# A change to a kernel

A Trainium2 kernel in raw Bass for eight cores. Each change is traced through the code before it is run; then its result is given, and at the end why.

## The inputs

From the reference program:

~~~python
D_MODEL = 1024
BATCH = 1
SEQ = 4096
DEPTH = 1
GRID_W = 64
CTX_LEN = 256
D_MIX = D_MODEL
D_A = D_MIX // 2
D_B = D_MIX - D_A
CHUNK = 128
SGU_GROUPS = 4
SGU_CH = D_A // SGU_GROUPS
NA_HEAD_DIM = 64
NA_HEADS = D_B // NA_HEAD_DIM
WIN_R = 8
WIN_C = 16
D_IN = 3 * D_A + 4 * D_B
BRANCH_WIDTHS = (D_A, D_A, D_A, D_B, D_B, D_B, D_B)
SPLIT_POINTS = tuple(int(s) for s in np.cumsum(BRANCH_WIDTHS)[:-1])
KV_START = 3 * D_A + D_B
KV_END = 3 * D_A + 3 * D_B
EPS = 1e-6
NEG_INF = -1e30
kernel_name = "hybrid_sgu_natten_prefix_block"
_drawn_inputs = setup_inputs
def setup_inputs(seed: int = 0) -> dict:
    key = jax.random.key(seed)
    ks = jax.random.split(key, 16)
    f32 = jnp.float32
    nrm = lambda k, shape: jax.random.normal(k, shape, dtype=f32)
    return {
        "x": nrm(ks[0], (BATCH, SEQ, D_MODEL)),
        "c": nrm(ks[1], (BATCH, D_MODEL)),
        "ctx": nrm(ks[2], (BATCH, CTX_LEN, D_MODEL)),
        "c_ctx": nrm(ks[3], (D_MODEL,)),
        "w_ada": nrm(ks[4], (DEPTH, D_MODEL, 3 * D_MODEL)) * (0.5 * D_MODEL ** -0.5),
        "b_ada": nrm(ks[5], (DEPTH, 3 * D_MODEL)) * 0.02,
        "norm_g": 1.0 + 0.02 * nrm(ks[6], (DEPTH, D_MODEL)),
        "w_in": nrm(ks[7], (DEPTH, D_MODEL, D_IN)) * D_MODEL ** -0.5,
        "sgu_norm_g": 1.0 + 0.02 * nrm(ks[8], (DEPTH, D_A)),
        "w_spatial": nrm(ks[9], (DEPTH, SGU_GROUPS, CHUNK, CHUNK)) * CHUNK ** -0.5,
        "b_spatial": nrm(ks[10], (DEPTH, SGU_GROUPS, CHUNK)) * 0.02,
        "q_norm_g": 1.0 + 0.02 * nrm(ks[11], (DEPTH, NA_HEAD_DIM)),
        "k_norm_g": 1.0 + 0.02 * nrm(ks[12], (DEPTH, NA_HEAD_DIM)),
        "rpb": nrm(ks[13], (DEPTH, NA_HEADS, 2 * WIN_R - 1, 2 * WIN_C - 1)) * 0.02,
        "w_out": nrm(ks[14], (DEPTH, D_MIX, D_MODEL)) * D_MIX ** -0.5,
    }
def setup_inputs(seed=0):
    import zlib
    import numpy as np
    out = dict(_drawn_inputs(seed))
    spreads = {}
    factors = {'ctx': 5.773,
     'b_ada': 6.379,
     'norm_g': 8.0,
     'sgu_norm_g': 8.0,
     'b_spatial': 8.0,
     'q_norm_g': 8.0,
     'k_norm_g': 8.0,
     'rpb': 8.0}
    for name, (base, spread) in spreads.items():
        noise = np.random.default_rng([zlib.crc32(name.encode()), seed]).standard_normal(out[name].shape)
        drawn = base * np.exp(spread * noise) if base else spread * noise
        out[name] = __import__('jax').numpy.asarray(drawn.astype(out[name].dtype))
    for name, factor in factors.items():
        out[name] = (out[name] * factor).astype(out[name].dtype)
    return out
~~~

## The kernel

This version passes the check below. Parts that the changes do not touch are left out, as marked.

~~~python
from contextlib import ExitStack
import numpy as np
import concourse.bass as bass
from concourse import mybir
F32 = mybir.dt.float32
F32R = mybir.dt.float32r
ACT = mybir.ActivationFunctionType
ALU = mybir.AluOpType
AX = mybir.AxisListType
CORES = 8
P = 128
D = 1024
KT = D // P
SEQ, CTX = 4096, 256
DA = 512
GROUPS = 4
H, DH = 8, 64
GW = 64
ROWS = SEQ // GW // CORES
OWN = ROWS * GW
OT = OWN // P
WR, WC = 8, 16
RPR, RPC = 2 * WR - 1, 2 * WC - 1
SLOTS = 2 * ROWS
LT = SLOTS * GW // P
TILES = LT + CTX // P
GR, HC = 4, 32
NG = OWN // P
KR, KC = GR + WR - 1, HC + WC // 2
LAT = KR * KC
KEYS = LAT + CTX
CR = 3
CHUNKS = [(r * KC, min(CR, KR - r) * KC) for r in range(0, KR, CR)] + [(LAT, P), (LAT + P, P)]
LC = len(CHUNKS) - 2
TR = KR + GR - 1
TPAD = HC - WC // 2
TW = RPC + 2 * TPAD + 1
ITEMS = NG * H
EPS = 1e-6
MASKED = 1e30
HIGHEST = 3.0e38
FIRST = OT
# ... lines 43 to 49 stand in the diff
SRING = 4
PARTS = ((0, 0), (0, 1), (1, 0))
V_STORES = 4
NKV, NIN, NW = 2 * KT, 7 * KT, 9 * KT
# ... lines 54 to 61 stand in the diff
B_SCORE = (2, 0)
# ... lines 63 to 68 stand in the diff
def k_bank(t):
    return FIRST_K[t] if t < FIRST else (7 if t % 2 else 5)
# ... lines 71 to 74 left out
    return late.index((t, job)) if (t, job) in late else t - 1 if job == "k" else None
def turn_bank(t):
    return B_TURN[(t + 1) % 3]
def build_program(nc):
# ... lines 79 to 85 left out
    wmod_d = inp("w_mod", [KT, P, 2 * D])
# ... lines 87 to 95 left out
    table_d = nc.dram_tensor("bias_tables", [NG, HC, H * TR, KC], F32, kind="Internal").ap()
    es = ExitStack()
    def sb(name, shape, dt=F32, stack=es):
        return stack.enter_context(nc.sbuf_tensor(name, shape, dt))
    def overlay(name, *stages):
        made, most = [], 0
        for stage in stages:
            with ExitStack() as here:
                made.append([sb(n, s, dt, here) for n, s, dt in stage])
            most = max(most, sum(int(np.prod(s[1:])) for _, s, _ in stage))
        sb(name, [P, most])
        return made
    def sem(name):
        return es.enter_context(nc.semaphore(name))
    ident = sb("ident", [P, P])
# ... lines 111 to 113 left out
    cond_tanh, pick = sb("cond_tanh", [P, 2 * KT]), sb("pick", [P, 2])
    gq = sb("gq_scaled", [P, 1])
    a_col, b_col = (sb(n, [P, 2, KT]) for n in ("a_col", "b_col"))
    minus_half, ones = sb("minus_half", [P, 16]), sb("ones", [P, 2])
# ... lines 118 to 121 left out
    bias, mask = [sb(f"bias{i}", [P, KEYS]) for i in range(BRING)], [sb(f"mask{i}", [P, LAT]) for i in range(2)]
    w_a = sb("w_a", [P, KT, 2, DA], F32R)
    raw = [sb(f"w_raw{i}", [P, DA]) for i in range(RAW)]
# ... lines 125 to 145 stand in the diff
        [("x_cols", [P, KT, P], F32), ("hf0", [P, GROUPS * P], F32), ("hf1", [P, GROUPS * P], F32)]
        + [(n, [P, KT, P], F32R) for n in ("s_hi0", "s_hi1", "s_lo0", "s_lo1")]
        + [("v_sb0", [P, DA], F32), ("v_sb1", [P, DA], F32)],
        [("spread_pad", [P, OT * DA], F32), ("gate_cond", [P, D], F32), ("gate_tanh", [P, D], F32),
         ("branch_pad", [P, 2 * OWN], F32), ("w_gate0", [P, D], F32), ("w_gate1", [P, D], F32)],
# ... lines 151 to 169 stand in the diff
    gate_cond_in = sem("gate_cond_in")
    x_in = [sem(f"x_in{i}") for i in range(2)]
    x_first_in = [sem(f"x_first_in{i}") for i in range(KT // 2)]
    wmod_in = [sem(f"w_mod_in{i}") for i in range(3)]
    raw_in = [sem(f"w_raw_in{i}") for i in range(RAW)]
# ... lines 175 to 178 left out
    bias_in = [sem(f"bias_in{i}") for i in range(BRING)]
# ... lines 180 to 183 left out
        sem(n) for n in ("consts_ready", "cond_tanhed", "cond_cleared", "cond_made", "picked", "pick_made"))
    mods_summed, mods_taken, mods_turned, cols_made = (
        sem(n) for n in ("mods_summed", "mods_taken", "mods_turned", "cols_made"))
# ... lines 187 to 195 stand in the diff
    squared, summed, meaned, rooted, qk_normed = (sem("qk_squared"), sem("qk_summed"), sem("qk_meaned"),
                                                  sem("qk_rooted"), sem("qk_normed"))
# ... lines 198 to 204 left out
    branch_used = sem("branch_used")
    ga_done, ga_tanhed, ga_silued, outa_made, outa_rounded = (
        sem("ga_done"), sem("ga_tanhed"), sem("ga_silued"), sem("outa_made"), sem("outa_rounded"))
    gate_tanhed, gate_cond_ready, gate_used, gate_summed, gate_spread, gate_made = (
        sem(n) for n in ("gate_tanhed", "gate_cond_ready", "gate_used", "gate_summed",
                         "gate_spread", "gate_made"))
# ... lines 211 to 226 left out
    def split_count(n):
# ... lines 228 to 234 stand in the diff
        ks = slice(4 * half, 4 * half + 4)
        return s_hi[t % 2][:, ks], s_lo[t % 2][:, ks]
    def three_products(bank, left, right, first, last):
        nc.tensor.matmul(bank, left[0], right[0], start=first, stop=False)
        nc.tensor.matmul(bank, left[0], right[1], start=False, stop=False)
        return nc.tensor.matmul(bank, left[1], right[0], start=False, stop=last)
    def key_places(t):
        at = SLOT_OF[t] * GW if t < LT else SLOTS * GW + (t - LT) * P
        hi, lo = (k_T[:, part, :, at:at + P] for part in range(2))
        return banks[:, turn_bank(t)].rearrange("p (h c) -> p h c", h=H // 2), hi, lo
    def query_piece(t, row):
        groups, at = slice(t // 2 * 2, t // 2 * 2 + 2), slice(2 * (t % 2) + row, P, GR)
        src = banks[:, TOK_BANKS[t]].rearrange("p (h r b c) -> p h r b c", h=H // 2, r=2, b=2)[:, :, row]
        return src, *(q[:, part, :, groups, at] for part in range(2))
    def group_tokens(ap, g):
        rg, half = divmod(g, 2)
        rows = ap[:, :, rg * GR * GW:(rg + 1) * GR * GW].rearrange("p a (r c) -> p a r c", c=GW)
        return rows[:, :, :, half * HC:(half + 1) * HC]
    with es, nc.Block() as block:
        @block.sync
        def _(sp):
            def load_x(t):
                if t >= FIRST + 2:
                    sp.wait_ge(x_squared, t - FIRST - 1)
                sp.dma_start(x_place(t)[:], x_d[t]).then_inc(x_arrived(t)[0], 16)
            def load_first(i):
                sp.dma_start(x_T[:, 2 * i:2 * i + 2].rearrange("p k c -> p (k c)"), x_first_d[i]
                             ).then_inc(x_first_in[i], 16)
            def load_columns(t):
                if t > FIRST:
                    sp.wait_ge(h_made, h_seq(t, 0))
# ... lines 266 to 273 stand in the diff
                sp.dma_start(raw[n % RAW][:], w_d[n]).then_inc(raw_in[n % RAW], 16)
            def store_v(t):
                sp.wait_ge(v_copied, t + 1)
                for half in range(2):
# ... lines 278 to 292 stand in the diff
            load_x(FIRST + 2)
# ... lines 294 to 296 left out
            for t in range(LATE, TILES):
# ... lines 298 to 303 left out
                if t - LATE < NG:
                    g = t - LATE
                    at = g // 2 * (H * TR * TW) + TPAD + WC - 1 - g % 2 * (WC // 2)
# ... lines 307 to 317 left out
            for b in range(2):
                sp.wait_ge(v_out[b], V_STORES * 16 * LT // 2)
            def load_gate(k):
                if k >= 2:
                    sp.wait_ge(gate_used, k - 1)
                sp.dma_start(w_gate[k % 2][:], wgate_d[k]).then_inc(wgate_in[k % 2], 16)
            def load_values(g, j):
                if g == 0 and j == 0:
# ... lines 326 to 332 stand in the diff
                rows = slice(GR * rg + CR * j, GR * rg + min(CR * (j + 1), KR))
                sp.dma_start(v_win[g % 2][j][0:CHUNKS[j][1], :], v_d[half, rows].rearrange("r c d -> (r c) d")
                             ).then_inc(vwin_in[g % 2][j], 16)
            def load_bias(t):
                if t >= BRING:
                    sp.wait_ge(added, t - BRING + 1)
                g, h = divmod(t, H)
                rows = bass.AP(table_d.tensor, (g * HC * H * TR + h * TR + GR - 1) * KC,
# ... lines 341 to 352 left out
            for n in range(NKV + KT, NIN):
# ... lines 354 to 356 left out
                if n == first_u:
                    sp.wait_ge(table_out, 16 * NG)
# ... lines 359 to 362 left out
                if n == first_u + BRING + 2:
                    load_mask(1)
                if n >= NIN - LC:
# ... lines 366 to 384 stand in the diff
            for n in range(NIN + KT + RAW, NW):
                load_w(n)
            for r in range(2 * OT):
                i, half = divmod(r, 2)
                sp.wait_ge(result_ready, r + 1)
# ... lines 390 to 394 left out
        def _(pool):
# ... lines 396 to 425 left out
            def split_w(n):
                pool.wait_ge(w_hi, n + 1)
                w = w_slot(n)
                nc.gpsimd.tensor_tensor(w[:, 1, :], raw[n % RAW][:], w[:, 0, :].bitcast(F32), ALU.subtract
                                        ).then_inc(w_split_pool, 1)
# ... lines 431 to 438 left out
            def mask_bias(t):
                g, b = t // H, t % BRING
                pool.wait_ge(bias_in[b], 16 * (t // BRING + 1))
# ... lines 442 to 455 stand in the diff
            def spread_rstd(t):
# ... lines 457 to 461 left out
            def tile_product(t, bank, weights, k):
                rows = slice(t * P, (t + 1) * P) if t < OT else slice(0, P)
# ... lines 464 to 466 left out
            def turn_heads(i, bank):
                pe.wait_ge(qk_normed, i + 1)
                for k in range(H // 2):
                    at = slice(k * P, (k + 1) * P)
                    last = nc.tensor.transpose(banks[:, bank, at], qkn[i % 2][:, at], ident[:])
                last.then_inc(turned, 1)
            def turn_keys(t):
# ... lines 474 to 478 left out
                    pe.wait_ge(turned_split, t - 2)
# ... lines 480 to 509 stand in the diff
            for t in range(FIRST):
                last = nc.tensor.transpose(banks[:, B_FIRST, t * P:(t + 1) * P],
# ... lines 512 to 530 stand in the diff
                pe.wait_ge(qk_normed, t - 1 if t >= FIRST + 2 else FIRST_K.index(k_bank(t)) + 1)
                for k in range(KT):
                    last = tile_product(t, k_bank(t), w_a, k)
# ... lines 534 to 609 left out
            def score(u):
                g, pair = divmod(u, PAIRS)
                rg, half = divmod(g, 2)
                if u:
                    pe.wait_ge(added, 2 * u)
                else:
                    pe.wait_ge(ua_gelued, GROUPS)
                    pe.wait_ge(turned_split, TILES + OT)
                    pe.wait_ge(gate_made, 1)
                latent = [k_T[:, part, pair, 0:SLOTS * GW].rearrange("p (r c) -> p r c", c=GW)[
                    :, GR * rg:GR * rg + KR, half * TPAD:half * TPAD + KC] for part in range(2)]
                context = [k_T[:, part, pair, SLOTS * GW:] for part in range(2)]
                for keys, first, size in ((latent, -LAT, LAT), (context, 0, CTX)):
                    for q_part, k_part in PARTS:
                        for parity in range(2):
                            rows = slice(parity * DH, (parity + 1) * DH)
                            at = B_SCORE[parity] * DA + DA + first
                            last = nc.tensor.matmul(bank_pairs[:, at:at + size], q[rows, q_part, pair, g, :],
                                                    keys[k_part][rows], start=(q_part + k_part == 0), stop=(q_part == 1))
                last.then_inc(scored, 1)
            def turn_probs(t):
                pe.wait_ge(exped, t + 1)
                if t == 0:
                    pe.wait_ge(ga_silued, 2)
                else:
                    pe.wait_ge(p_copied_a, t)
                    pe.wait_ge(p_copied_d, t)
                for j, (first, n) in enumerate(CHUNKS):
                    at = B_PT * DA + j * P
                    last = nc.tensor.transpose(bank_pairs[0:n, at:at + P], scores[t % SRING][:, first:first + n], ident[:])
                last.then_inc(p_turned, 1)
# ... lines 641 to 671 left out
            def out_products(i, half, second):
                rows = slice(i * P, (i + 1) * P)
# ... lines 674 to 685 left out
            def between_gates(step):
                if step == 2:
# ... lines 688 to 698 stand in the diff
                if u % PAIRS == 0:
                    turn_denominators(u // PAIRS - 1)
            turn_probs(ITEMS - 2)
            pe.wait_ge(added, ITEMS)
            pe.wait_ge(branch_used, 2 * GROUPS)
# ... lines 704 to 723 left out
        def _(act):
            def round_w(n):
                act.wait_ge(raw_in[n % RAW], 16 * (n // RAW + 1))
                if n >= NKV + KT:
                    before, k = divmod(n - NKV - KT, KT)
                    if k < KT - 1 or n >= NIN + KT:
                        act.wait_ge(w_used, (KT - 1) * before + k + 1)
                    else:
                        act.wait_ge((q_done, gb_done, va_done, ua_done, ga_done)[before], GROUPS)
                elif n >= NKV:
                    act.wait_ge(k_done, TILES)
                nc.scalar.activation(w_slot(n)[:, 0, :], raw[n % RAW][:], ACT.Copy).then_inc(w_hi, 1)
# ... lines 736 to 741 left out
            def take_mods(j):
# ... lines 743 to 758 stand in the diff
                act.wait_ge(cols_made, j + 1)
                nc.scalar.activation(act_hi[:, j, 0:FIRST * P], x_T[:, j], ACT.Identity, scale=a_col[:, 0, j:j + 1],
                                     bias=b_col[:, 0, j:j + 1]).then_inc(h_rounded, 1)
            def round_h(t, half):
# ... lines 763 to 766 left out
                for k in range(4):
                    j, at = 4 * half + k, slice(k * P, (k + 1) * P)
# ... lines 769 to 781 left out
            def copy_v(t):
# ... lines 783 to 785 left out
                nc.scalar.activation(v_sb[t % 2][:] if t < LT else v_ctx[:, t - LT, :], banks[:, v_bank(t)],
                                     ACT.Copy).then_inc(v_copied, 1)
            def round_keys(t):
                act.wait_ge(turned, t + 1)
                src, hi, _ = key_places(t)
                nc.scalar.activation(hi, src, ACT.Identity, scale=cols[:, C_GK:C_GK + 1]).then_inc(turned_hi, 1)
            def round_queries(t):
                act.wait_ge(turned, TILES + t + 1)
                for row in range(2):
# ... lines 795 to 813 stand in the diff
            square_heads(1)
# ... lines 815 to 889 left out
            def exp_item(t):
                act.wait_ge(added, t + 1)
                g, h = divmod(t, H)
                if g >= 2 and h == 0:
                    act.wait_ge(recip_ready, g - 1)
                s = t % SRING
                nc.scalar.activation(scores[s][:], scores[s][:], ACT.Exp, scale=-1.0,
                                     bias=least[:, s:s + 1], accum_out=den[:, g % 2, h:h + 1]
# ... lines 898 to 906 stand in the diff
                                     banks[0:rows, B_PT].rearrange("p (j c) -> p j c", j=LC), ACT.Copy
                                     ).then_inc(p_copied_a, 1)
            def tanh_gate(c):
                act.wait_ge(ga_done, c + 1)
                act.wait_ge(branch_used, c + 1)
                nc.scalar.activation(branch[c][:], banks[:, TOK_BANKS[c]], ACT.Tanh, scale=0.5
                                     ).then_inc(ga_tanhed, 1)
            def round_outa(c):
# ... lines 915 to 934 stand in the diff
                    nc.scalar.activation(group_tokens(act_hi[:, 4:8], g), group_tokens(sg_T[:], g), ACT.Copy
                                         ).then_inc(outb_rounded, 1)
            act.wait_ge(outb_made, NG)
# ... lines 938 to 942 left out
        def _(dve):
            def split_w(n):
                dve.wait_ge(w_hi, n + 1)
                w = w_slot(n)
                nc.vector.tensor_tensor(w[:, 1, :], raw[n % RAW][:], w[:, 0, :].bitcast(F32), ALU.subtract
                                        ).then_inc(w_split, 1)
# ... lines 949 to 991 left out
            def split_keys(t):
                src, hi, lo = key_places(t)
                dve.wait_ge(turned_hi, t + 1)
                nc.vector.scalar_tensor_tensor(
                    out=lo, in0=src, scalar=cols[:, C_GK:C_GK + 1], in1=hi.bitcast(F32),
                    op0=ALU.mult, op1=ALU.subtract).then_inc(turned_split, 1)
            def split_queries(t):
                dve.wait_ge(turned_hi, TILES + t + 1)
                for row in range(2):
                    src, hi, lo = query_piece(t, row)
                    for b in range(2):
                        last = nc.vector.scalar_tensor_tensor(
                            out=lo[:, :, b], in0=src[:, :, b], scalar=gq[:], in1=hi[:, :, b].bitcast(F32),
# ... lines 1005 to 1027 stand in the diff
                nc.vector.tensor_scalar(hf[j % 2][:], x_T[:, j], a_col[:, 0, j:j + 1], b_col[:, 0, j:j + 1],
                                        ALU.mult, ALU.add).then_inc(h_made, 1)
                dve.wait_ge(h_made, j + 1)
# ... lines 1031 to 1036 stand in the diff
            nc.vector.scalar_tensor_tensor(out=cond_st[:, :, 0:2].rearrange("p k c -> p c k"), in0=halves(cond_tanh[:]),
                                           scalar=1.0, in1=halves(cols[:, C_COND:C_COND + 2 * KT]), op0=ALU.add,
                                           op1=ALU.mult).then_inc(cond_made, 1)
# ... lines 1040 to 1043 left out
            nc.vector.tensor_scalar(pick[:], pick[:], 0.5, None, ALU.mult).then_inc(pick_made, 1)
            dve.wait_ge(cols_in, 16)
# ... lines 1046 to 1065 stand in the diff
            mean_x(FIRST)
            mean_x(FIRST + 1)
# ... lines 1068 to 1188 left out
            def add_bias(t):
                dve.wait_ge(scored, t // 2 + 1)
                dve.wait_ge(bias_ready, t + 1)
                if t == 0:
                    dve.wait_ge(bias_cleared, BRING)
                if t >= SRING:
                    dve.wait_ge(p_turned, t - SRING + 1)
                at, s = B_SCORE[t % 2] * DA + DA - LAT, t % SRING
                nc.vector.tensor_tensor_reduce(
                    out=scores[s][:], in0=bank_pairs[:, at:at + KEYS], in1=bias[t % BRING][:], scale=1.0,
                    scalar=HIGHEST, op0=ALU.add, op1=ALU.min, accum_out=least[:, s:s + 1]
# ... lines 1200 to 1208 stand in the diff
                                      ).then_inc(p_copied_d, 1)
            def silu_gate(c):
                dve.wait_ge(ga_tanhed, c + 1)
                nc.vector.scalar_tensor_tensor(out=branch[c][:], in0=branch[c][:], scalar=1.0,
                                               in1=banks[:, TOK_BANKS[c]], op0=ALU.add, op1=ALU.mult
                                               ).then_inc(ga_silued, 1)
            def split_outa(c):
# ... lines 1216 to 1231 stand in the diff
                    dve.wait_ge(recip_turned, g)
# ... lines 1233 to 1243 left out
            def gate_outputs(g):
# ... lines 1245 to 1247 left out
                nc.vector.tensor_tensor(out, by_group(B_O[g % 2]), out, ALU.mult).then_inc(outb_made, 1)
            def split_outputs(g):
                dve.wait_ge(outb_rounded, g + 1)
# ... lines 1251 to 1264 stand in the diff
                    gate_outputs(t // H - 1)
# ... lines 1266 to 1273 left out
            for r in range(2 * OT):
                i, half = divmod(r, 2)
                at = slice(half * DA, (half + 1) * DA)
# ... lines 1277 to 1289 left out
    rows = SEQ // GW
# ... lines 1291 to 1317 left out
    both = lambda v: np.tile(f(v)[0], 2)[:, None]
# ... lines 1319 to 1322 left out
    w_mod = f(w_ada)[0][:, :2 * D].reshape(KT, P, 2, KT, P).transpose(3, 1, 0, 2, 4).reshape(KT, P, 2 * D)
# ... lines 1324 to 1327 left out
    weights = np.concatenate([np.stack([k_b, v_b], axis=1).reshape(2 * KT, P, DA), q_b, g_b, v_a, u_a, g_a, out])
# ... lines 1329 to 1336 left out
    for core in range(CORES):
        slots = [SLOT_OF[t] + r for t in range(LT) for r in range(2)]
        tiles = x2[[grid_row(core, s) for s in slots]].reshape(LT, P, D)
        rows = np.concatenate([tiles, ctx2])
# ... lines 1341 to 1352 left out
~~~

## The check

Each version is built for the chip and then run in the instruction-level simulator with its race detector on. The run must end, and the outputs must be finite and agree with the reference within bounds. A version can fail by a data race, a semaphore race, a deadlock, NaN or inf, wrong values, a read of memory that it has not written, or a refusal by the build. The simulator fills memory that was never written with NaN and refuses most reads of bytes that still belong to an earlier tile.

## Change 1, to the kernel above

~~~diff
--- before.py
+++ after.py
@@ -43,7 +43,7 @@
 LATE = FIRST - 1
 RAW = 4
 EARLY_SUMS = 2
-LATE_WEIGHTS = 7
+RAMP = 6
 BRING = 4
 PAIRS = 8 // 2
 PRING = 4
@@ -54,8 +54,9 @@
 C_NORM, C_SHIFT, C_SCALE, C_GATE, C_COND, C_GQ, C_GK, NCOL = (*(i * KT for i in range(5)), 6 * KT, 6 * KT + 1, 6 * KT + 2)
 SLOT_OF = [GR + 2 * i for i in range(OT)] + [0, 2, GR + ROWS, GR + ROWS + 2]
 B_MOD, QUADS = 4, 4
-B_SUMS, B_FIRST = (0, 1, 2, 3), 5
+B_SUMS, B_FIRST = (0, 1, 2, 3), 3
 B_RSTD = 4
+WARM_UP, WARM_ON = 36, 8
 B_TURN = (1, 2, 3)
 FIRST_K, FIRST_V = (7, 5, 0, 1), (6, 2, 3)
 COL_BANKS, TOK_BANKS = (0, 1, 2, 3), (4, 5, 6, 7)
@@ -63,6 +64,8 @@
 B_PT, B_O = 4, (6, 7)
 B_OUT = ((2, 3), (0, 1), (4, 5), (6, 7))
 HALF = KT // 2
+GROUPED = ((0,), (1,), (2, 3), (4, 5), (6, 7))
+SUM_AT = {0: 1, 1: 1, 3: 0, 5: 0}
 STEPS = [[(k, c) for c in range(4)] for k in range(HALF)] + [[(k, c) for k in range(HALF, KT)] for c in range(4)]
 QUERY_TURNS = {0: (0, 1), 1: (2,), 3: (3,)}
 POOL_SPLITS = range(NKV + 2 * KT, NKV + 3 * KT)
@@ -125,21 +128,22 @@
     act_hi, act_lo = sb("act_hi", [P, KT, OWN], F32R), sb("act_lo", [P, KT, OWN], F32R)
     v_ctx = sb("v_ctx", [P, CTX // P, DA])
     gate_bc = sb("gate_bc", [P, D])
-    (*w_mod, x_T), (k_T,) = overlay(
-        "at_keys", [(f"w_mod{i}", [P, KT, 2 * P], F32) for i in range(3)] + [("x_T", [P, KT, FIRST * P], F32)],
+    (w_mod, x_T), (k_T,) = overlay(
+        "at_keys", [("mod_blocks", [P, 3, KT, 2 * P], F32), ("x_T", [P, KT, FIRST * P], F32)],
         [("k_T", [P, 2, H // 2, SLOTS * GW + CTX], F32R)])
-    (w_b,), (q, *more_scores), out_bufs = overlay(
+    (w_b,), (q, *more), out_bufs = overlay(
         "at_queries", [("w_b", [P, KT, 2, DA], F32R)],
-        [("q", [P, 2, H // 2, NG, P], F32R)] + [(f"scores{i}", [P, KEYS], F32) for i in range(2, SRING)],
+        [("q", [P, 2, H // 2, NG, P], F32R)] + [(f"scores{i}", [P, KEYS], F32) for i in range(2, SRING)]
+        + [(f"p_T{i}", [P, len(CHUNKS), P], F32) for i in range(2)],
         [(f"x_res{i}", [P, D], F32) for i in range(OT)] + [(f"result{i}", [P, DA], F32) for i in range(4)])
     x_res, result = out_bufs[:OT], out_bufs[OT:]
     x_t, (sg_T,) = overlay("at_silu", [(f"x_t{i}", [P, D], F32) for i in range(2)],
                            [("silu_gT", [P, GROUPS, OWN], F32)])
     (cond_st, *mod_part), (qkn0, qkn1, _, squares), at_scores = overlay(
-        "at_scores", [("cond_st", [P, KT, P // QUADS], F32)] + [(f"mod_part{i}", [P, 2 * P], F32) for i in range(2)],
+        "at_scores", [("cond_st", [P, KT, P // QUADS], F32)] + [(f"mod_part{i}", [P, 4 * P], F32) for i in range(2)],
         [("qkn0", [P, DA], F32), ("qkn1", [P, DA], F32), ("context_pad", [P, D], F32), ("squares", [P, DA], F32)],
         [(f"scores{i}", [P, KEYS], F32) for i in range(2)])
-    qkn, scores = (qkn0, qkn1), (*at_scores, *more_scores)
+    qkn, scores = (qkn0, qkn1), (*at_scores, *more[:2])
     (_, squares_T, rstd_bc), streaming, spreading, gating, attending = overlay(
         "at_stream",
         [("first_pad", [P, 2 * D], F32), ("squares_T", [P, KT, FIRST * P], F32), ("rstd_bc", [P, FIRST * P], F32)],
@@ -151,19 +155,18 @@
         [("v_gate", [P, OT, DA], F32), ("mixed", [P, GROUPS, OWN], F32)]
         + [(f"branch{c}", [P, OWN], F32) for c in range(GROUPS)],
         [(f"v_win{i}", [P, DA], F32) for i in range(LC)]
-        + [("p_T0", [P, len(CHUNKS), P], F32), ("p_T1", [P, len(CHUNKS), P], F32)]
         + [(f"v_win{LC + i}", [P, DA], F32) for i in range(LC)]
-        + [("stream_pad", [P, DA], F32), ("rden", [P, DA], F32)])
+        + [("stream_pad", [P, GROUPS * OWN], F32), ("rden", [P, DA], F32)])
     x_cols, hf0, hf1, s_hi0, s_hi1, s_lo0, s_lo1, v_sb0, v_sb1 = streaming
     hf, s_hi, s_lo, v_sb = (hf0, hf1), (s_hi0, s_hi1), (s_lo0, s_lo1), (v_sb0, v_sb1)
     gate_cond, gate_tanh, w_gate = spreading[1], spreading[2], spreading[4:6]
     v_gate, mixed, branch = gating[0], gating[1], gating[2:]
-    p_T, v_win, rden = attending[LC:LC + 2], (attending[:LC], attending[LC + 2:LC + 2 + LC]), attending[-1]
+    v_win, rden = (attending[:LC], attending[LC:2 * LC]), attending[-1]
     (junk,), (ws_T, bs_bc, sgu_bc), late_p_T = overlay(
         "at_spatial", [("junk", [P, D], F32)],
         [("ws_T", [P, GROUPS, P], F32), ("bs_bc", [P, GROUPS, P], F32), ("sgu_bc", [P, DA], F32)],
         [(f"p_T{i}", [P, len(CHUNKS), P], F32) for i in (2, 3)])
-    p_T = (*late_p_T, *p_T)
+    p_T = (*late_p_T, *more[2:])
     banks = es.enter_context(nc.psum_tensor("banks", [P, 8, DA], F32))
     bank_pairs = banks[:].rearrange("p b c -> p (b c)")
     cols_in, spatial_in = sem("cols_in"), sem("spatial_in")
@@ -187,9 +190,8 @@
     w_hi, w_split, w_split_pool, w_used = sem("w_hi"), sem("w_split"), sem("w_split_pool"), sem("w_used")
     x_squared, x_meaned, x_rooted = sem("x_squared"), sem("x_meaned"), sem("x_rooted")
     columns_in, rstd_spread = sem("x_columns_in"), sem("x_rstd_spread")
-    ones_ready, even_squared, odd_squared, pair_added, first_summed, first_meaned, first_rooted = (
-        sem(n) for n in ("ones_ready", "even_squared", "odd_squared", "pair_added", "first_summed", "first_meaned",
-                         "first_rooted"))
+    ones_ready, first_squared, first_added, first_summed, first_meaned, first_rooted = (
+        sem(n) for n in ("ones_ready", "first_squared", "first_added", "first_summed", "first_meaned", "first_rooted"))
     first_spread, first_taken, x_scaled = sem("first_spread"), sem("first_taken"), sem("x_scaled")
     h_made, h_rounded, h_split = sem("h_made"), sem("h_rounded"), sem("h_split")
     k_done, v_done, q_done = sem("k_done"), sem("v_done"), sem("q_done")
@@ -228,7 +230,12 @@
         if n in POOL_SPLITS:
             return w_split_pool, n - POOL_SPLITS.start + 1
         return w_split, n + 1 - (len(POOL_SPLITS) if n >= POOL_SPLITS.stop else 0)
-    mod_places = banks[:, B_MOD, 2 * P:2 * P + 2], banks[:, B_MOD, 2 * P + 2:2 * P + 4]
+    def group_of(j):
+        return next(i for i, group in enumerate(GROUPED) if j in group)
+    def mod_places(j):
+        at = 4 * GROUPED[group_of(j)].index(j)
+        return banks[:, B_MOD, at:at + 2], banks[:, B_MOD, at + 2:at + 4]
+    late_splits = {RAMP + 2 + 2 * k: NIN + RAW + k for k in range(2 * HALF)}
     def h_seq(t, half):
         return KT + 2 * (t - FIRST) + half
     def h_parts(t, half):
@@ -266,8 +273,8 @@
                 sp.dma_start(x_cols[:], x_cols_d[t - FIRST]).then_inc(columns_in, 16)
             def load_mod(j):
                 if j >= 3:
-                    sp.wait_ge(mods_summed, j - 2)
-                sp.dma_start(w_mod[j % 3][:].rearrange("p k c -> p (k c)"), wmod_d[j]).then_inc(wmod_in[j % 3], 16)
+                    sp.wait_ge(mods_summed, group_of(j - 3) + 1)
+                sp.dma_start(w_mod[:, j % 3].rearrange("p k c -> p (k c)"), wmod_d[j]).then_inc(wmod_in[j % 3], 16)
             def load_w(n):
                 if n >= RAW:
                     sp.wait_ge(*split_count(n - RAW))
@@ -278,15 +285,24 @@
                     for r in range(2):
                         at = r * GW + half * TPAD
                         sp.dma_start(v_d[half, SLOT_OF[t] + r], v_sb[t % 2][at:at + KC, :]).then_inc(v_out[t % 2], 16)
+            for i in range(2):
+                load_first(i)
             sp.dma_start(cols[:], cols_d).then_inc(cols_in, 16)
-            for i in range(KT // 2):
+            for i in range(2, KT // 2):
                 load_first(i)
             load_mod(0)
-            for j in range(KT):
-                load_w(2 * j)
-                load_w(2 * j + 1)
-                if j + 1 < KT:
-                    load_mod(j + 1)
+            for n in range(2):
+                load_w(n)
+            load_mod(1)
+            for n in range(2, 4):
+                load_w(n)
+            load_mod(2)
+            for j in range(3, KT):
+                load_mod(j)
+                load_w(2 * j - 2)
+                load_w(2 * j - 1)
+            for n in range(2 * KT - 2, 2 * KT):
+                load_w(n)
             load_x(FIRST)
             load_columns(FIRST)
             load_x(FIRST + 1)
@@ -326,7 +342,6 @@
                     sp.wait_ge(mix_done, OT)
                 elif g == 1 and j == 0:
                     sp.wait_ge(outa_made, GROUPS)
-                    sp.wait_ge(branch_used, 2 * GROUPS)
                 elif g >= 2:
                     sp.wait_ge(summed_v, PAIRS * (g - 1))
                 rg, half = divmod(g, 2)
@@ -366,19 +381,16 @@
                     load_values(0, n - NIN + LC)
             for n in range(NIN, NIN + BRING):
                 load_w(n)
+            late_loads = {t + BRING + 1: n for t, n in late_splits.items()}
             for t in range(BRING, ITEMS):
                 g, h = divmod(t, H)
                 load_bias(t)
-                if t >= BRING + 2 and t < BRING + 2 + HALF:
-                    load_w(NIN + HALF + t - BRING - 2)
-                if g == 1 and h >= LC:
-                    load_values(1, h - LC)
-                if g >= 2 and h < LC:
+                if t in late_loads:
+                    load_w(late_loads[t])
+                if g and h < LC:
                     load_values(g, h)
                 if h == 2 and 1 < g + 1 < NG:
                     load_mask(g + 1)
-                if 2 * H + LC <= t < 2 * H + LC + RAW:
-                    load_w(NIN + KT + t - 2 * H - LC)
             sp.wait_ge(scored, ITEMS // 2)
             for i in range(OT):
                 sp.dma_start(x_res[i][:], x_d[i]).then_inc(xres_in, 16)
@@ -442,14 +454,20 @@
                 pool.wait_ge(mask_in[g % 2], 16 * (g // 2 + 1))
                 nc.gpsimd.tensor_tensor(bias[b][:, 0:LAT], mask[g % 2][:], bias[b][:, 0:LAT],
                                         ALU.subtract).then_inc(bias_ready, 1)
-            for t in range(BRING):
-                mask_bias(t)
-            for c in range(GROUPS):
+            def mix_gate(c):
                 pool.wait_ge(ga_silued, c + 1)
                 pool.wait_ge(branch_used, GROUPS)
                 nc.gpsimd.tensor_tensor(branch[c][:], branch[c][:], mixed[:, c, :], ALU.mult
                                         ).then_inc(outa_made, 1)
-            for t in range(BRING, ITEMS):
+            for t in range(BRING):
+                mask_bias(t)
+            mix_gate(0)
+            mask_bias(BRING)
+            mask_bias(BRING + 1)
+            for c in range(1, GROUPS):
+                mix_gate(c)
+                mask_bias(BRING + 1 + c)
+            for t in range(BRING + 1 + GROUPS, ITEMS):
                 mask_bias(t)
         @block.tensor
         def _(pe):
@@ -480,30 +498,40 @@
                 turn_heads(t, turn_bank(t))
             pe.wait_ge(ident_ready, 1)
             pe.wait_ge(ones_ready, 1)
-            for i in range(KT // 2):
-                pe.wait_ge(pair_added, i + 1)
-                for t in range(FIRST):
-                    last = nc.tensor.matmul(banks[:, B_SUMS[t], 0:2], squares_T[:, 2 * i, t * P:(t + 1) * P],
-                                            ones[:], start=(i == 0), stop=(i == KT // 2 - 1))
+            def warm(count):
+                for _ in range(count):
+                    nc.tensor.matmul(banks[:, FIRST_K[0], 0:P], ident[:], ident[:], start=True, stop=True)
+            warm(WARM_UP)
+            pe.wait_ge(first_added, KT - 1)
+            for t in range(FIRST):
+                last = nc.tensor.matmul(banks[:, B_SUMS[t], 0:2], squares_T[:, 0, t * P:(t + 1) * P], ones[:],
+                                        start=True, stop=True)
             last.then_inc(first_summed, 1)
-            def sum_mods(j):
-                if j == 0:
+            def sum_mods(i):
+                group = GROUPED[i]
+                if i == 0:
                     pe.wait_ge(cond_made, 1)
                 else:
-                    pe.wait_ge(cols_made, j)
-                pe.wait_ge(wmod_in[j % 3], 16 * (j // 3 + 1))
+                    pe.wait_ge(cols_made, group[0])
+                for j in group:
+                    pe.wait_ge(wmod_in[j % 3], 16 * (j // 3 + 1))
+                places = sorted(j % 3 for j in group)
+                slots = slice(places[0], places[-1] + 1, max(places[-1] - places[0], 1))
                 for k in range(KT):
                     rows = slice(k % QUADS * (P // QUADS), (k % QUADS + 1) * (P // QUADS))
-                    last = nc.tensor.matmul(banks[rows, B_MOD, 0:2 * P], cond_st[:, k, :], w_mod[j % 3][:, k, :],
-                                            start=(k < QUADS), stop=(k >= KT - QUADS))
+                    last = nc.tensor.matmul(banks[rows, B_MOD, 0:2 * P * len(group)], cond_st[:, k, :],
+                                            w_mod[:, slots, k, :], start=(k < QUADS), stop=(k >= KT - QUADS))
                 last.then_inc(mods_summed, 1)
-            def turn_mods(j):
-                if j == 0:
+            def turn_mods(i):
+                if i == 0:
                     pe.wait_ge(pick_made, 1)
-                pe.wait_ge(mods_taken, j + 1)
-                for s in range(2):
-                    last = nc.tensor.matmul(mod_places[s], mod_part[j % 2][:, s * P:(s + 1) * P], pick[:],
-                                            start=True, stop=True)
+                pe.wait_ge(mods_taken, i + 1)
+                places = sorted(j % 3 for j in GROUPED[i])
+                for j in GROUPED[i]:
+                    for s in range(2):
+                        at = (2 * places.index(j % 3) + s) * P
+                        last = nc.tensor.matmul(mod_places(j)[s], mod_part[i % 2][:, at:at + P], pick[:],
+                                                start=True, stop=True)
                 last.then_inc(mods_turned, 1)
             sum_mods(0)
             pe.wait_ge(first_rooted, 1)
@@ -512,19 +540,20 @@
                                            x_rstd[:, t:t + 1].to_broadcast([P, P]), ident[:])
             last.then_inc(first_spread, 1)
             turn_mods(0)
+            warm(WARM_ON)
             for j in range(KT):
                 pe.wait_ge(h_split, j + 1)
                 for weights, first_banks, done in ((w_a, FIRST_K, k_done), (w_b, FIRST_V, v_done)):
                     pe.wait_ge(w_split, 2 * j + 1 + int(weights is w_b))
                     for t, bank in enumerate(first_banks):
+                        if weights is w_a and j in SUM_AT:
+                            if t == SUM_AT[j]:
+                                sum_mods(group_of(j + 1))
+                            if t == SUM_AT[j] + 2:
+                                turn_mods(group_of(j + 1))
                         last = tile_product(t, bank, weights, j)
                         if j == KT - 1:
                             last.then_inc(done, 1)
-                        if j + 1 < KT and weights is w_a:
-                            if t == 1:
-                                sum_mods(j + 1)
-                            if t == FIRST - 1:
-                                turn_mods(j + 1)
                     if j == KT - 1 and weights is w_a:
                         spread_rstd(FIRST)
             def keys(t):
@@ -688,11 +717,18 @@
                     spread_gate()
                 if step == 3:
                     score(0)
+                if step == HALF:
+                    score(1)
+                if step == HALF + 2:
+                    turn_probs(0)
+                    score(2)
             block_of_products(NKV + 4 * KT, TOK_BANKS, False, lambda c: pe.wait_ge(mix_biased, c + 1), ga_done,
                               between_gates)
             for u in range(1, ITEMS // 2):
-                score(u)
-                turn_probs(2 * u - 2)
+                if u > 2:
+                    score(u)
+                if u > 1:
+                    turn_probs(2 * u - 2)
                 if u >= 2:
                     sum_values(u - 2)
                 turn_probs(2 * u - 1)
@@ -743,16 +779,16 @@
                 act.wait_ge(mods_summed, j + 1)
                 if j >= 2:
                     act.wait_ge(mods_turned, j - 1)
-                nc.scalar.activation(mod_part[j % 2][:], banks[:, B_MOD, 0:2 * P], ACT.Copy).then_inc(mods_taken, 1)
+                part = slice(0, 2 * P * len(GROUPED[j]))
+                nc.scalar.activation(mod_part[j % 2][:, part], banks[:, B_MOD, part], ACT.Copy).then_inc(mods_taken, 1)
             def tanh_cond():
                 act.wait_ge(cols_in, 16)
                 nc.scalar.activation(cond_tanh[:], cols[:, C_COND:C_COND + 2 * KT], ACT.Tanh, scale=0.5
                                      ).then_inc(cond_tanhed, 1)
-            def square_even(i):
-                act.wait_ge(x_first_in[i], 16)
-                nc.scalar.activation(squares_T[:, 2 * i], x_T[:, 2 * i], ACT.Square).then_inc(even_squared, 1)
+            def square_first(j):
+                act.wait_ge(x_first_in[j // 2], 16)
+                nc.scalar.activation(squares_T[:, j], x_T[:, j], ACT.Square).then_inc(first_squared, 1)
             def take_first():
-                act.wait_ge(first_spread, 1)
                 nc.scalar.activation(rstd_bc[:], banks[:, B_FIRST], ACT.Copy).then_inc(first_taken, 1)
             def round_first_h(j):
                 act.wait_ge(x_scaled, j + 1)
@@ -795,19 +831,22 @@
                     src, hi, _ = query_piece(t, row)
                     last = nc.scalar.activation(hi, src, ACT.Identity, scale=gq[:])
                 last.then_inc(turned_hi, 1)
+            for j in range(HALF):
+                square_first(j)
             tanh_cond()
-            for i in range(KT // 2):
-                square_even(i)
+            for j in range(HALF, KT):
+                square_first(j)
             take_mods(0)
             round_w(0)
-            take_first()
             for j in range(KT):
                 if j:
                     round_w(2 * j)
                 round_first_h(j)
+                if j == 0:
+                    take_first()
                 round_w(2 * j + 1)
-                if j + 1 < KT:
-                    take_mods(j + 1)
+                if j in SUM_AT:
+                    take_mods(group_of(j + 1))
             square_x(FIRST)
             square_x(FIRST + 1)
             square_heads(0)
@@ -898,9 +937,7 @@
                                      ).then_inc(exped, 1)
             def copy_probs(t):
                 act.wait_ge(p_turned, t + 1)
-                if 2 <= t < PRING:
-                    act.wait_ge(outa_made, t)
-                elif t >= PRING:
+                if t >= PRING:
                     act.wait_ge(summed_v, (t - PRING) // 2 + 1)
                 rows = CHUNKS[0][1]
                 nc.scalar.activation(p_T[t % PRING][0:rows, 0:LC, :],
@@ -915,20 +952,29 @@
                 act.wait_ge(outa_made, c + 1)
                 act.wait_ge(ga_done, GROUPS)
                 nc.scalar.activation(act_hi[:, c, :], branch[c][:], ACT.Copy).then_inc(outa_rounded, 1)
-            for k in range(HALF):
-                round_w(n + k)
             for t in range(2):
                 exp_item(t)
-            for c in range(GROUPS):
+            tanh_gate(0)
+            for t in range(2, 4):
+                exp_item(t)
+            for c in range(1, 3):
                 tanh_gate(c)
-            for t in range(2, ITEMS + 2):
+            copy_probs(0)
+            exp_item(4)
+            tanh_gate(3)
+            copy_probs(1)
+            exp_item(5)
+            for t in range(2, RAMP - 2):
+                copy_probs(t)
+            for t in range(RAMP, ITEMS + 2):
                 copy_probs(t - 2)
                 if t < ITEMS:
                     exp_item(t)
-                if t - 2 < GROUPS:
-                    round_outa(t - 2)
-                if 0 <= t - LATE_WEIGHTS < HALF:
-                    round_w(NIN + HALF + t - LATE_WEIGHTS)
+                c, odd = divmod(t - RAMP, 2)
+                if c < GROUPS and not odd:
+                    round_outa(c)
+                if c < 2 * HALF and odd:
+                    round_w(NIN + c)
                 if t >= H + 5 and t % H == 5:
                     g = t // H - 1
                     act.wait_ge(outb_made, g + 1)
@@ -1005,23 +1051,24 @@
                             op0=ALU.mult, op1=ALU.subtract)
                 last.then_inc(turned_split, 1)
             def make_cols(j):
-                dve.wait_ge(mods_turned, j + 1)
-                shift, scale = mod_places
+                dve.wait_ge(mods_turned, group_of(j) + 1)
+                shift, scale = mod_places(j)
                 nc.vector.tensor_scalar(b_col[:, :, j], shift, cols[:, C_SHIFT + j:C_SHIFT + j + 1], None, ALU.add)
                 nc.vector.tensor_scalar(a_col[:, :, j], scale, scale1[:, j:j + 1],
                                         cols[:, C_NORM + j:C_NORM + j + 1], ALU.add, ALU.mult).then_inc(cols_made, 1)
-            def add_squares(i):
-                dve.wait_ge(x_first_in[i], 16)
-                nc.vector.tensor_tensor(squares_T[:, 2 * i + 1], x_T[:, 2 * i + 1], x_T[:, 2 * i + 1], ALU.mult
-                                        ).then_inc(odd_squared, 1)
-                dve.wait_ge(even_squared, i + 1)
-                dve.wait_ge(odd_squared, i + 1)
-                nc.vector.tensor_tensor(squares_T[:, 2 * i], squares_T[:, 2 * i], squares_T[:, 2 * i + 1], ALU.add
-                                        ).then_inc(pair_added, 1)
+            def add_squares(j):
+                if j > 1:
+                    dve.wait_ge(first_added, j - 1)
+                dve.wait_ge(first_squared, j + 1)
+                nc.vector.tensor_tensor(squares_T[:, 0], squares_T[:, 0], squares_T[:, j], ALU.add).then_inc(first_added, 1)
             def scale_x(j):
                 if j == 0:
+                    dve.wait_ge(first_spread, 1)
+                    rows = banks[:, B_FIRST]
+                else:
                     dve.wait_ge(first_taken, 1)
-                nc.vector.tensor_tensor(x_T[:, j], x_T[:, j], rstd_bc[:], ALU.mult).then_inc(x_scaled, 1)
+                    rows = rstd_bc[:]
+                nc.vector.tensor_tensor(x_T[:, j], x_T[:, j], rows, ALU.mult).then_inc(x_scaled, 1)
             def make_first_h(j):
                 dve.wait_ge(x_scaled, j + 1)
                 dve.wait_ge(cols_made, j + 1)
@@ -1031,6 +1078,8 @@
                 dve.wait_ge(h_rounded, j + 1)
                 nc.vector.tensor_tensor(act_lo[:, j, 0:FIRST * P], hf[j % 2][:], act_hi[:, j, 0:FIRST * P].bitcast(F32),
                                         ALU.subtract).then_inc(h_split, 1)
+            for j in range(1, HALF):
+                add_squares(j)
             dve.wait_ge(cond_tanhed, 1)
             dve.wait_ge(cond_cleared, 1)
             halves = lambda ap: ap.rearrange("p (c k) -> p c k", c=2)
@@ -1046,20 +1095,22 @@
             nc.vector.tensor_scalar(scale1[:], cols[:, C_SCALE:C_SCALE + KT], 1.0, None, ALU.add)
             nc.vector.tensor_scalar(gq[:], cols[:, C_GQ:C_GQ + 1], -DH ** -0.5, None, ALU.mult
                                     ).then_inc(consts_ready, 1)
-            for i in range(KT // 2):
-                add_squares(i)
+            for j in range(HALF, KT):
+                add_squares(j)
             dve.wait_ge(first_summed, 1)
             nc.vector.tensor_scalar(x_meansq[:, 0:FIRST], banks[:, B_SUMS[0]:B_SUMS[-1] + 1, 0], 1.0 / D, EPS, ALU.mult, ALU.add
                                     ).then_inc(first_meaned, 1)
+            split_w(0)
             dve.wait_ge(consts_ready, 1)
-            make_cols(0)
-            split_w(0)
             scale_x(0)
             for j in range(KT):
                 if j:
                     split_w(2 * j)
+                if j in (0, 1) or j % 2 == 0:
                     make_cols(j)
                 make_first_h(j)
+                if j > 1 and j % 2 == 0:
+                    make_cols(j + 1)
                 split_w(2 * j + 1)
                 if j + 1 < KT:
                     scale_x(j + 1)
@@ -1200,9 +1251,7 @@
                 ).then_inc(added, 1)
             def copy_probs(t):
                 dve.wait_ge(p_turned, t + 1)
-                if 2 <= t < PRING:
-                    dve.wait_ge(outa_made, t)
-                elif t >= PRING:
+                if t >= PRING:
                     dve.wait_ge(summed_v, (t - PRING) // 2 + 1)
                 nc.vector.tensor_copy(p_T[t % PRING][:, LC:, :],
                                       banks[:, B_PT + 1, 0:CTX].rearrange("p (j c) -> p j c", j=2)
@@ -1216,16 +1265,20 @@
                 dve.wait_ge(outa_rounded, c + 1)
                 nc.vector.tensor_tensor(act_lo[:, c, :], branch[c][:], act_hi[:, c, :].bitcast(F32), ALU.subtract
                                         ).then_inc(branch_used, 1)
-            for k in range(HALF):
-                split_w(n + k)
             for t in range(2):
                 add_bias(t)
-            for c in range(GROUPS):
+            silu_gate(0)
+            for t in range(2, 4):
+                add_bias(t)
+            for c in range(1, 3):
                 silu_gate(c)
-            for t in range(2, 2 + GROUPS):
-                add_bias(t)
-                copy_probs(t - 2)
-                split_outa(t - 2)
+            copy_probs(0)
+            add_bias(4)
+            copy_probs(1)
+            add_bias(5)
+            silu_gate(3)
+            for t in range(2, RAMP - 2):
+                copy_probs(t)
             def invert(g):
                 dve.wait_ge(exped, H * (g + 1))
                 if g:
@@ -1251,14 +1304,17 @@
                 nc.vector.tensor_tensor(group_tokens(act_lo[:, 4:8], g), group_tokens(sg_T[:], g),
                                         group_tokens(act_hi[:, 4:8], g).bitcast(F32), ALU.subtract
                                         ).then_inc(outb_split, 1)
-            for t in range(2 + GROUPS, ITEMS + 2):
+            for t in range(RAMP, ITEMS + 2):
                 if t < ITEMS:
                     add_bias(t)
                 if t % H == 0:
                     invert(t // H - 1)
                 copy_probs(t - 2)
-                if 1 <= t - LATE_WEIGHTS <= HALF:
-                    split_w(NIN + HALF + t - LATE_WEIGHTS - 1)
+                c, odd = divmod(t - RAMP - 1, 2)
+                if 0 <= c < GROUPS and not odd:
+                    split_outa(c)
+                if t - RAMP >= 2 and c < 2 * HALF and odd:
+                    split_w(NIN + c)
                 if t >= H + 2 and t % H == 2:
                     scale_gate(t // H - 1)
                 if t >= H + 4 and t % H == 4:
~~~

### Trace

1. Hunks in order.
- Constants: `LATE_WEIGHTS` goes, `RAMP = 6` comes, `B_FIRST` 5 to 3, warm-up counts, `GROUPED`, `SUM_AT`.
- Overlays: one `mod_blocks` tensor, `mod_part` 4*P wide, two `p_T` moved beside `q`, `stream_pad` enlarged.
- Semaphores `first_squared`, `first_added` replace three.
- SP: load order, `load_mod` wait, `load_values` wait dropped, late weight loads.
- Pool: `mix_gate` interleaved with `mask_bias`.
- PE: warm matmuls, single square sum, grouped `sum_mods`/`turn_mods`, earlier scores.
- ACT and DVE: squares, `take_mods`, `take_first`, the ramp, late rounding and splitting.

2. Space. `mod_blocks` is 3*8*256 = 6144 words and `x_T` 4096: 10240, equal to `k_T` (2*4*1280). At queries: q 4096, two scores 1392, two `p_T` 1536, together 7024, below `w_b` at 8192. At scores: 256 + 1024 = 1280, below 2560. Attending: 2048 + 2048 + 2048 + 512 = 6656, below streaming at 7168. Nothing grows.

3. Squares. ACT's `square_first(j)` writes each slice; DVE adds j = 1..7 into slice 0, waiting `first_squared, j + 1` and, for j > 1, `first_added, j - 1`. PE waits `first_added, KT - 1` = 7. Each PE sum starts and stops by itself. Does the tanh create a cycle? DVE adds 1..3 before `cond_tanhed`; ACT squares 0..3 before `tanh_cond`. No cycle.

4. Bank 3 now holds a sum and then the rstd rows. PE overwrites it after `first_rooted`, which follows DVE's mean. DVE reads it in `scale_x(0)` after `first_spread`, one PSUM input only. ACT's `take_first` lost its wait: can both engines read bank 3 together? The Trainium skill's PSUM page counts read against read as a collision. `take_first` stands after `round_first_h(0)`, which waits `x_scaled, 1`, so DVE has finished.

5. The next writer of bank 3 is the third V product at j = 0. PE waits `w_split` 2; split_w(1) waits `w_hi` 2; `round_w(1)` is behind `take_first` on ACT. The skill calls ScalarE's queue strict FIFO, and the later instruction's completion carries the read. `scale_x(1)` waits `first_taken` for the SBUF copy. Ordered.

6. Warm matmuls write bank 7, columns 0:128, from `ident` after `ident_ready`. No reader; the K product restarts that bank with its start flag.

7. Mod groups, addresses. Group (2,3) has slots 2,0: sorted [0,2], slice(0,3,2), so block 3 lands in columns 0:256 and block 2 in 256:512. `places.index(j % 3)` gives 1 for j = 2 and 0 for j = 3. Groups (4,5) and (6,7) use slots 1,2 and 0,1. Output is 512 fp32 columns, exactly one bank. Results go to columns 0..7 of that same bank, over sums; `turn_mods` waits `mods_taken, i + 1` first. The start flags there clear bits, not data, so the earlier results in the bank survive.

8. Mod groups, waits. `sum_mods(i)` waits `cols_made, group[0]`: 1, 2, 4, 6, each covering every earlier column read. `load_mod(5)` waits `mods_summed` 3 (slot 2 held j = 2); `load_mod(6)` waits 3 (j = 3); `load_mod(7)` waits 4 (j = 4). All right.

9. Does the chain run? SP: mod3 needs sum 1; w4, w5 need splits of 0, 1; mod4 needs sum 2, issued at PE j = 0, t = 1; w6, w7 need splits 2, 3; mod5 needs sum 3, at PE j = 1, which itself needs mod 2 and 3. Sum 4 at PE j = 3 needs mod 4, 5 and `cols_made` 4, and DVE makes column 3 at its j = 2. Mod7 follows w10, w11, needing split 7 at DVE j = 3. Sum 5 at PE j = 5 needs columns 0..5; column 5 is made at DVE j = 4. ACT's `take_mods` stands at j = 0, 1, 3, 5, matching. `make_cols` runs 0, 1, 2, 3, ..., 7 once each. No cycle.

10. `split_w(0)` moved before the `consts_ready` wait: it needs `w_hi` 1, ACT's `round_w(0)` after `take_mods(0)`, which needs `sum_mods(0)`; PE issues that before waiting on `first_rooted`. It closes.

11. Ramp on PE. `score(1)` waits `added` 2, turn_probs(0) waits `exped` 1 and `ga_silued` 2, `score(2)` waits `added` 4. DVE: add 0, 1, silu 0, add 2, 3, silu 1, 2, copy 0, add 4, copy 1, add 5, silu 3. ACT: exp 0, 1, tanh 0, exp 2, 3, tanh 1, 2, copy 0, exp 4, tanh 3, copy 1, exp 5. If the hook precedes step 6, ga_done 2 suffices for its waits; silu 2 then follows step 6. If it follows, the same holds. The body that calls the hook is left out; that it is called for steps 4 and 6 cannot be confirmed.

12. PSUM in the ramp. `turn_probs(0)` writes banks 4 and 5, the ga banks of c = 0, 1; `ga_silued` 2 follows both readers. Bank 6 is overwritten by sum_values(0), issued after turn_probs(2), which waits `p_copied_d` and `p_copied_a` 2; DVE's copies follow silu 2 and ACT's follow tanh 2. Closed.

13. Pool: masks 0-3, mix 0, masks 4, 5, mix 1, mask 6, mix 2, mask 7, mix 3, mask 8, then from 9. add 4 needs `bias_ready` 5, needing `ga_silued` 1; add 6 needs 7, needing `ga_silued` 2. Bias 4..7 loads need `added` 1..4. SP's `load_values(1, 0)` at t = 8 waits `outa_made` 4, needing masks up to 7 and silu 3, none behind that SP wait.

14. Dropped waits. `v_win[1]` occupies words 2048..4096, exactly `mixed`, whose last reader is Pool's mix; `outa_made` 4 covers it. Branches at 4096..6144 lie under `stream_pad`, so `branch_used` is not needed there. `rden` stays at 6144. `p_T[2]`, `p_T[3]` at 5488..7024 of the query area overlap no branch or mixed; `w_b` was read by V products before. Late overlap is with `result2/3`, written after output products that follow every `sum_values` on PE.

15. `p_T[0]` overlays `ws_T` and `bs_bc`, now earlier. Its copy waits `p_turned` 1; PE's block waited `mix_biased` for its four banks before turning. `sgu_bc` is likely used before mixing; its readers are in lines left out.

16. Late weights: ACT rounds NIN+c at t = 7..21, DVE splits at t = 8..22 (t = 6 gives c = -1, excluded by both guards), SP loads NIN+4..NIN+11 at t = 13..27. Load NIN+4 needs split NIN at t = 8; ACT wants it at t = 15. `load_bias(13)` needs only `added` 10. Then NIN+12 onwards as before. `round_outa` at t = 6, 8, 10, 12 precedes `split_outa` at 7, 9, 11, 13.

17. Weighing: no fault was met. The riskiest new access is ACT's unguarded `take_first` of bank 3, closed by `act.wait_ge(x_scaled, j + 1)` before it and `w_hi` behind it; the unseen hook caller remains. The forecast is a pass.

Verdict before the run: it passes the check (chance of passing: 84 in 100).

### Result

The version passed the check. It also gave the right result on a Trainium2 chip.

## Why change 1 passed

A near version failed with a data race:

~~~text
PsumBankConflict: PSUM bank conflict (core 0): PE WRITE(banks) and the earlier Activation READ(banks) both use PSUM bank 5, partitions 0-31, and nothing orders them: the earlier instruction is Activation instruction #13 and engine PE is only synchronized with Activation instructions through #12.
Prior Instruction I-2952 : ACT Activation out=[dt.float32@rstd_bc_set:[[512, 128], [1, 512]]] in=[dt.float32@banks_set+2560:[[4096, 128], [1, 512]], 0, 1, 0] func=ActivationFunctionType.Copy  update:S[first_taken]++1
[cut]
~~~

From that version to this one:

~~~diff
--- before.py
+++ after.py
@@ -55,5 +55,5 @@
 SLOT_OF = [GR + 2 * i for i in range(OT)] + [0, 2, GR + ROWS, GR + ROWS + 2]
 B_MOD, QUADS = 4, 4
-B_SUMS, B_FIRST = (0, 1, 2, 3), 5
+B_SUMS, B_FIRST = (0, 1, 2, 3), 3
 B_RSTD = 4
 WARM_UP, WARM_ON = 36, 8
~~~

Moving `take_first()` behind `round_first_h(0)` in ACT's loop leaves its read of `banks[:, B_FIRST]` open to the first PE write of that bank. `B_FIRST = 3` keeps this right. `FIRST_K = (7, 5, 0, 1)` does not name bank 3, so the first rewrite is the third V product, bank 3 of `FIRST_V = (6, 2, 3)`. It waits for `w_split` 2; `split_w(1)` waits for `w_hi` 2; that comes from `round_w(1)`, queued on ACT after `take_first()`.

The near version has bank 5, the second K product at j = 0. PE has waited there for `h_split` 1 and `w_split` 1 and, in `sum_mods(1)`, for `cols_made` 1 and `wmod_in[1]` 16, none of which follows `take_first()`. `h_split` 1 reaches back to `round_first_h(0)`. ACT issues four squares, the tanh, four more squares, `take_mods(0)`, `round_w(0)`, `round_first_h(0)` and then `take_first()`: numbers 1 to 13. The message agrees: "Activation instruction #13", PE synchronized "through #12". The access pattern, `rstd_bc` as output and an offset of 2560 = 5 * 512, shows the same read; the K product as the PE write is likely, since that side is not named.

The rule is the PSUM page's: a TensorE write and a ScalarE read of one bank and quadrant may not overlap. DVE's read of the bank is ordered before ACT's by `act.wait_ge(x_scaled, j + 1)`.

The trace in hindsight. The forecast was right. Steps 4 and 5 decided it: one orders ACT's read behind DVE's, the other finds the next writer of bank 3 and the `w_split` 2, `w_hi` 2 chain. Step 17 names that same access as the riskiest. Recounted and agreeing: 10240 and 7024 words, the `mods_summed` waits 3, 3, 4, rounding at t = 7..21, splits at 8..22, loads at 13..27.

Steps 11 and 15 rest on the left-out body of `block_of_products`, and step 15 also on unseen readers of `sgu_bc`. The pass settles both doubts for the simulator; the right result on the chip agrees with it.

To carry over. When a PSUM read is moved later in its engine's queue, find the first later write to that bank by its bank number, and check that the semaphore values the writer waits for reach past the moved read, not just to the instruction before it.
